# A change to a kernel

A Trainium2 kernel in raw Bass. Each change is traced through the code before it is run; then its result is given, and at the end why.

## The inputs

From the reference program:

~~~python
D_MODEL = 1024
BATCH = 1
SEQ = 128
DEPTH = 2
DEC_BATCH = 1
DEC_SEQ = 256
PAST_LEN = 128
GRID_W = 64
N_A_LAYERS = (DEPTH + 1) // 2
N_C_LAYERS = DEPTH // 2
MIX_W = D_MODEL
A_W = MIX_W // 2
HD_A = 64
H_A = A_W // HD_A
W_LORA = 64
A_LORA = 64
G_LORA = 128
A_COLS = 3 * A_W + 2 * W_LORA + 2 * A_LORA + G_LORA
B_W = MIX_W - A_W
H_B = 4
GD_B = B_W // H_B
CHUNK = 128
AB_COLS = A_COLS + 2 * B_W
CONV_W = 31
CONV_HALF = CONV_W // 2
N_KEYS = 128
N_EXPERTS = N_KEYS * N_KEYS
PEER_HEADS = 8
PEER_TOPK = 16
D_QUERY = 256
D_HALF = D_QUERY // 2
PEER_BLOCK = 128
EPS = 1e-6
LN_EPS = 1e-5
GN_EPS = 64e-5
kernel_name = 'hybrid_rwkv7_gmlp_conformer_peer_dit_step'
~~~

The reference program's inputs, by name, type and shape:

~~~text
x_prompt: float32 [1, 128, 1024]
x_sample: float32 [1, 256, 1024]
state_rwkv: float32 [1, 1, 2, 8, 64, 64]
c: float32 [1, 1024]
c_ctx: float32 [1024]
w_mod: float32 [2, 1024, 6144]
b_mod: float32 [2, 6144]
norm1: float32 [2, 1024]
norm2: float32 [2, 1024]
norm_f: float32 [1024]
w_in_ab: float32 [1, 1024, 2944]
mu_a: float32 [1, 1920]
w0: float32 [1, 2, 512]
w2: float32 [1, 2, 64, 512]
a0: float32 [1, 2, 512]
a2: float32 [1, 2, 64, 512]
g2: float32 [1, 128, 512]
k_k: float32 [1, 512]
k_a: float32 [1, 512]
r_k: float32 [1, 512]
lnx_g: float32 [1, 512]
lnx_b: float32 [1, 512]
lnv_g: float32 [1, 512]
lnv_b: float32 [1, 512]
w_s: float32 [1, 4, 128, 128]
b_s: float32 [1, 4, 128]
w_out_ab: float32 [1, 1024, 1024]
w_pw1: float32 [1, 1024, 2048]
b_pw1: float32 [1, 2048]
conv_k: float32 [1, 31, 1024]
conv_b: float32 [1, 1024]
lnc_g: float32 [1, 1024]
lnc_b: float32 [1, 1024]
w_pw2: float32 [1, 1024, 1024]
b_pw2: float32 [1, 1024]
w_query: float32 [2, 1024, 2048]
sub_keys: float32 [2, 2, 128, 128]
expert_u: float32 [2, 16384, 1024]
expert_v: float32 [2, 16384, 1024]
~~~

## The kernel

This version passes the check below. Parts that the changes do not touch are left out, as marked.

~~~python
from contextlib import ExitStack
import numpy as np
import concourse.bass as bass
from concourse import mybir
P = 128
D = 1024
DC = D // P
T_CTX, T_LAT = 128, 256
T = T_CTX + T_LAT
GROUPS = ((0, T_CTX), (T_CTX, T))
A_W = 512
HEAD = 64
NP_ = A_W // P
A_CH = 15
IN_CH = 23
# ... lines 16 to 26 left out
NK = 128
RING = 4
# ... lines 29 to 33 left out
SEQ_TILES = 16 + NK * 2
ALU = mybir.AluOpType
ACT = mybir.ActivationFunctionType
AX = mybir.AxisListType.X
F32 = mybir.dt.float32
F32R = mybir.dt.float32r
BF16 = mybir.dt.bfloat16
U32 = mybir.dt.uint32
EPS, LN_EPS, GN_EPS = 1e-6, 1e-5, 64e-5
DECAY = float(np.exp(-0.5))
LOWEST = -3.4e38
# ... lines 45 to 51 stand in the diff
    ("eye64", 64), ("keep", 2 * TS), ("ones", 128), ("mu", 15), ("w0", 8), ("a0", 8), ("k_k", 4), ("k_a", 4),
    ("r_k", 4), ("lnx_g", 4), ("lnx_b", 4), ("lnv_g", 4), ("lnv_b", 4), ("w2", A_W), ("a2", A_W), ("g2", A_W),
    ("w_sT", 4 * P), ("b_s", 4 * P),
    ("s0", 2 * NP_ * HEAD),
]
def offsets(entries):
    at, out = 0, {}
    for name, n in entries:
        out[name] = (at, n)
        at += n
# ... lines 62 to 70 stand in the diff
    _at += _n
N_DENSE0 = POS["peer0"]
N_DENSE = POS["peer1"] - SEQ_TILES
T_Q0, T_PW1, T_Q1 = N_DENSE0, N_DENSE0 + 16, N_DENSE + 16
EARLY = 2
def dense(n):
    return n + 1 - (SEQ_TILES if n >= POS["pw1"] else 0)
START = [("q", j) for j in range(16)] + [("u", j) for j in range(JQ)]
# ... lines 79 to 106 left out
MOD_COL = 448
# ... lines 108 to 135 left out
def build_trunk(nc, x_t, small_d, mixer_d, w_tiles, e_u, e_v, y_t, s_new):
    ctx = ExitStack()
    with ctx:
        def sb(name, cols, dt=F32):
            return ctx.enter_context(nc.sbuf_tensor(name, [P, cols], dt))
        def sem(name):
            return ctx.enter_context(nc.semaphore(name))
        x_sb = sb("x_sb", DC * T)
        x3 = x_sb[:, :].rearrange("p (c t) -> p c t", t=T)
        ring = sb("ring", RING * D)
# ... lines 146 to 152 stand in the diff
        ARENA = 44096 - NMIXER - DC * T - 4
        with ExitStack() as mixers:
            h_sb = mixers.enter_context(nc.sbuf_tensor("h_sb", [P, DC * T + 4], F32))
            smallm = mixers.enter_context(nc.sbuf_tensor("smallm", [P, NMIXER], F32))
            arena = mixers.enter_context(nc.sbuf_tensor("arena", [P, ARENA], F32))
        with ExitStack() as parts:
            parts.enter_context(nc.sbuf_tensor("before_parts", [P, DC * T + 4 + NMIXER + IN_AT], F32))
            in_split = parts.enter_context(nc.sbuf_tensor("in_split", [P, IN_SPLIT * 2 * D], F32R))
            in_h = parts.enter_context(nc.sbuf_tensor("in_h", [P, 2 * DC * T], F32R))
        assert IN_AT + IN_SPLIT * 2 * D + 2 * DC * T <= ARENA - MROW
        in_hp = in_h[:, :].rearrange("p (x c t) -> p x c t", x=2, t=T)
        h3 = h_sb[:, 0:DC * T].rearrange("p (c t) -> p c t", t=T)
        split = sb("split", SPLIT * 2 * D, F32R)
        h_parts = sb("h_parts", 2 * DC * T, F32R)
        hp4 = h_parts[:, :].rearrange("p (x c t) -> p x c t", x=2, t=T)
        coef_parts = sb("coef_parts", 2 * 2 * T, F32R)
        cp4 = coef_parts[:, :].rearrange("p (s x t) -> p s x t", s=2, t=T)
        routes_t = sb("routes_t", 2 * T)
        gate_t = sb("gate_t", 3 * T, BF16)
        hot_i = sb("hot_i", 2 * GRP * P, BF16)
        hot_j = sb("hot_j", GRP * JQ, BF16)
        hot_g = sb("hot_g", GRP * 3 * JQ, BF16)
        gate_sum = sb("gate_sum", GRP // 2 * JQ)
        QW = JQ * T
        gated = sb("gated", 2 * QW)
        bank = [ctx.enter_context(nc.psum_tensor("bank%d" % i, [P, 512], F32)) for i in range(8)]
        def sm(name, a=0, b=None):
            buf, at = (small, SM) if name in SM else (smallm, MX)
            o, n = at[name]
            return buf[:, o + a:o + (n if b is None else b)]
        def ar(o, n):
            assert o + n <= ARENA, (o, n)
            return arena[:, o:o + n]
        mod4 = modv[:, :].rearrange("p (l c g) -> p l c g", l=2, g=2)
        scale5 = scale[:, :].rearrange("p (l n c g) -> p l n c g", l=2, n=2, g=2)
        s_x = sem("x_landed")
# ... lines 189 to 195 left out
        row_ready = sem("mod_rows_evacuated")
        row_mm = sem("mod_rows_transposed")
# ... lines 198 to 213 left out
        silc_ready = sem("silc_ready")
        mod_ready = sem("mod_scale_ready")
        mod_added = sem("mod_bias_added")
# ... lines 217 to 238 left out
        st_rt = sem("stat_roots")
# ... lines 240 to 348 left out
        both = take(4096)
# ... lines 350 to 355 left out
        oh2 = both[:, 2048:4096].rearrange("p (h k a) -> p h k a", h=8, a=16)
        fv = take(T).rearrange("p (b h k) -> p b h k", b=3, k=16)
        fi = take(T).bitcast(U32).rearrange("p (b h k) -> p b h k", b=3, k=16)
        fa_u = take(T).bitcast(U32).rearrange("p (b h k) -> p b h k", b=3, k=16)
        fb_u = take(T).bitcast(U32).rearrange("p (b h k) -> p b h k", b=3, k=16)
        fa = take(T).rearrange("p (b h k) -> p b h k", b=3, k=16)
        fb = take(T).rearrange("p (b h k) -> p b h k", b=3, k=16)
# ... lines 363 to 369 stand in the diff
            return a[:, m, :].rearrange("p (r t) -> p r t", t=ROW)
        block = ctx.enter_context(nc.Block())
        @block.sync
        def _(sp):
            def put(n, src, free, count):
                if free is not None:
                    sp.wait_ge(free, count)
                sl = n % RING
                sp.dma_start(ring[:, sl * D:(sl + 1) * D], src).then_inc(w_land[sl], 16)
            def load(n, src):
# ... lines 380 to 384 left out
                elif m < POS["pw1"]:
                    put(n, src, lo_ready, m - N_DENSE0 + 1)
                elif m < POS["peer1"]:
                    put(n, src, dense_used, dense(m))
                else:
                    put(n, src, lo_ready, SEQ_TILES + m - POS["peer1"] + 1)
            def experts(l, wq):
                base = POS["peer%d" % l]
                E0 = SEQ_TILES * l
                for k, (kind, j) in enumerate(START):
                    load(base + k, w_tiles[wq + j] if kind == "q" else e_u[l, j])
                for first, uq, vq, _ in PHASES:
                    kinds = [(e_u, uq)] * (uq is not None) + [(e_v, vq)] * (vq is not None)
                    steps = 4 // len(kinds)
                    with sp.Fori(0, JQ // steps) as it:
                        for k in range(4):
                            src, q = kinds[k % len(kinds)]
                            j = val(it, steps, q * JQ + k // len(kinds))
                            put(base + first + k, src[l, bass.ds(j, 1), :, :].rearrange("o i d -> (o i) d"),
# ... lines 404 to 418 stand in the diff
                sp.dma_start(s_new[d].rearrange("q p i -> p q i"), sm("s0", d * 256, (d + 1) * 256)
                             .rearrange("p (q i) -> p q i", i=HEAD)).then_inc(s_out, 16)
            experts(0, T_Q0)
            for n in range(POS["pw1"], POS["peer1"]):
                load(n, w_tiles[n - POS["pw1"] + T_PW1])
            experts(1, T_Q1)
            for c in range(0, DC, 2):
                sp.wait_ge(y_ready, c + 2)
                sp.dma_start(y_t.rearrange("(c p) t -> p c t", p=P)[:, c:c + 2], ph[:, c:c + 2]).then_inc(s_out, 16)
            sp.wait_ge(s_out, 16 * (2 + DC // 2))
        @block.gpsimd
        def _(pool):
# ... lines 431 to 436 left out
            def rests(l):
                n0, e0 = POS["peer%d" % l], SEQ_TILES * l
                def rest(k, i=0):
                    r, p_ = (n0 + k) % RING, (e0 + k) % SPLIT
                    pool.wait_ge(hi_ready, val(i, 4, e0 + k + 1))
                    pool.tensor_tensor(split[:, (2 * p_ + 1) * D:(2 * p_ + 2) * D], ring[:, r * D:(r + 1) * D],
# ... lines 443 to 451 left out
                with pool.Fori(0, SEQ_TILES // 4 - 1) as it:
                    for k in range(4, 8):
                        rest(k, it)
            for m in range(IN_CH):
# ... lines 456 to 460 left out
                r, o = (POS["in"] + m) % RING * D, m % IN_SPLIT * 2 * D
                pool.wait_ge(in_hi, m + 1)
                pool.tensor_tensor(in_split[:, o + D:o + 2 * D], ring[:, r:r + D], in_split[:, o:o + D].bitcast(F32),
# ... lines 464 to 479 left out
        @block.scalar
        def _(act):
            st = Steps(act, a_step)
            norm_n = [0]
            def mod_evac(k):
                act.wait_ge(dense_used, dense(POS["mod%d" % k] + 7))
                if k >= 2:
# ... lines 487 to 493 stand in the diff
                r, p_ = n % RING, (SEQ_TILES * l + e) % SPLIT
                i = 0 if it is None else it
                act.wait_ge(w_land[r], val(i, 16, 16 * (n // RING + 1)))
                act.wait_ge(tile_used, val(i, 4, SEQ_TILES * l + e + 1))
                act.activation(split[:, 2 * p_ * D:(2 * p_ + 1) * D], ring[:, r * D:(r + 1) * D], ACT.Copy)\
                   .then_inc(hi_ready, 1)
            def in_round(m):
                n = POS["in"] + m
                act.wait_ge(w_land[n % RING], 16 * (n // RING + 1))
                o = m % IN_SPLIT * 2 * D
                act.activation(in_split[:, o:o + D], ring[:, n % RING * D:(n % RING + 1) * D], ACT.Copy)\
                   .then_inc(in_hi, 1)
            def norm_act(l, which, ready=None, count=None):
                u = norm_n[0]
                norm_n[0] += 1
                sq3, h3, root = norm_bufs(which)[:3]
                for c in range(DC):
                    if ready is not None:
                        act.wait_ge(ready, count(c))
# ... lines 513 to 518 stand in the diff
                        for m in range(IN_SPLIT):
                            in_round(m)
                    if which == 1 and l == 0:
                        act.wait_ge(s_out, 32)
                    if which == 1:
                        for e in range(EARLY):
                            round_tile(l, e)
                    for c in range(DC):
                        act.wait_ge(xn_ready, DC * u + c + 1)
                        a, b = GROUPS[1]
                        act.activation(h3[:, c, a:b], sq3[:, c, a:b], ACT.Identity,
                                       scale=scale5[:, l, which, c, 1:2],
                                       bias=mod4[:, l, 24 * which + c, 1:2]).then_inc(h_ready, 1)
                        if (l, which) == (0, 0):
                            act.wait_ge(h_ready, c + 1)
                            act.activation(in_hp[:, 0, c], h3[:, c], ACT.Copy).then_inc(in_h_hi, 1)
                        if which == 1:
                            act.wait_ge(h_ready, DC * (2 * l + 1) + c + 1)
# ... lines 537 to 546 stand in the diff
                act.wait_ge(dense_used, dense(POS["in"] + m))
                if m + IN_SPLIT < IN_CH:
                    in_round(m + IN_SPLIT)
                ps = bank[m % 4]
                if m < A_CH:
                    st.mark(act.activation(zp[:, m, 1:1 + T_CTX], ps[:, 0:T_CTX], ACT.Copy))
                    act.activation(zp[:, m, 1 + LAT0:1 + TS], ps[:, T_CTX:T], ACT.Copy).then_inc(z_evac, 1)
                else:
                    dst = gu[:, m - 15, :] if m < 19 else gv[:, m - 19, :]
                    act.activation(dst, ps[:, 0:T], ACT.Copy).then_inc(z_evac, 1)
            for g in range(4):
                act.wait_ge(st_in, g + 1)
                act.activation(gs[:, g, :], gc[:, g, :], ACT.Square).then_inc(act_ready, 1)
# ... lines 560 to 566 stand in the diff
            act.wait_ge(zs_ready, A_CH)
            act.wait_ge(gm_ev, 4)
            act.activation(th, zs[:, 12, :], ACT.Tanh).then_inc(act_ready, 1)
# ... lines 570 to 576 stand in the diff
            for d in range(2):
                if d == 1:
                    act.wait_ge(rw_mm, RW_AT[(0, "Y", 3)] + 1)
                else:
                    act.wait_ge(lw_sum, 1)
                for p in range(4):
                    act.wait_ge(lw_mm, 8 * d + 2 * p + 1)
                    act.activation(tmp1[:, p, :], bank[p][:, 0:TS], ACT.Sigmoid,
                                   bias=sm("w0", 4 * d + p, 4 * d + p + 1)).then_inc(lw_ev, 1)
                    act.wait_ge(lw_mm, 8 * d + 2 * p + 2)
                    act.activation(tmp2[:, p, :], bank[4 + p][:, 0:TS], ACT.Sigmoid,
                                   bias=sm("a0", 4 * d + p, 4 * d + p + 1)).then_inc(lw_ev, 1)
                act.wait_ge(lw_sum, 2 * d + 2)
                act.activation(rt_, tmp3, ACT.Exp, scale=-DECAY).then_inc(ex_ready, 1)
# ... lines 591 to 597 stand in the diff
                    act.wait_ge(rw_mm, j + 1)
                    ps = bank[j % 8]
                    if name == "VTOK":
                        dst = vtok[:, g * 512:(g + 1) * 512]
                    elif name == "BTOK":
                        dst = btok[:, g * 512:(g + 1) * 512]
                    elif name == "KTOK":
                        dst = ktok[:, g * 512:(g + 1) * 512]
# ... lines 606 to 613 left out
                    if name in ("X", "U"):
                        w = 256 * len(SCAN[d][g])
                        act.activation(dst[:, 0:w], ps[:, 0:w], ACT.Copy).then_inc(rw_evA, 1)
                    else:
                        act.activation(dst, ps[:, :], ACT.Copy).then_inc(rw_evA, 1)
            act.wait_ge(st_in, 5)
            act.activation(gq, gy, ACT.Square).then_inc(act_ready, 1)
            for p in range(4):
                act.wait_ge(st_mm, 12 + p + 1)
                act.activation(gmean[:, p, :], bank[4 + p][:, 0:TS], ACT.Sqrt, bias=epsb[:, 2:3]).then_inc(st_rt, 1)
            norm_act(0, 1, res_done, lambda c: c + 1)
            def peer_act(l):
                E0, U0, V0, M0 = SEQ_TILES * l, NK * l, NK * l, NK * l
                for e in range(EARLY, SPLIT):
                    round_tile(l, e)
                for e, (kind, j) in enumerate(START):
                    act.wait_ge(tile_used, E0 + e + 1 + SPLIT)
                    if kind == "q":
                        if j >= 2:
                            act.wait_ge(s_mm, 16 * l + j - 1)
                        act.activation(q_sb[:, j % 2, :], bank[j % 2][:, 0:T], ACT.Copy).then_inc(q_evac, 1)
# ... lines 635 to 642 left out
                for k in range(3):
                    act.wait_ge(route_t, 3 * l + k + 1)
                    act.activation(routeT[:, k, :] if k < 2 else gateT[:, 0, :], bank[2 + k][:, 0:T], ACT.Copy)\
                           .then_inc(route_e, 1)
                for first, uq, vq, gq_ in PHASES:
# ... lines 648 to 650 left out
                    def coef_hi(i, s):
                        v = val(i, steps, V0 + vq * JQ + s)
                        sl = s % 2
                        act.activation(cp4[:, sl, 0, :],
                                       buf4[:, vq % 2, bass.ds(val(i, steps, s), 1), :].rearrange("p o t -> p (o t)"),
                                       ACT.Copy).then_inc(chi, 1)
# ... lines 657 to 684 left out
                for b in range(3):
                    for hf in range(2):
                        act.activation(otok[:, b, hf * 512:(hf + 1) * 512], bank[2 * b + hf][:, :], ACT.Copy)\
                           .then_inc(out_evac, 1)
            def scores(l, j):
# ... lines 690 to 692 left out
                act.activation(sc_sb[:, j % 2, :, :], bank[2 + j % 2][:, 0:T].rearrange("p (b k) -> p b k", k=P),
                               ACT.Copy).then_inc(s_evac, 1)
            peer_act(0)
            norm_act(1, 0, out_used, lambda c: 2 * c + 2)
            for m in range(8):
                act.wait_ge(dense_used, dense(POS["pw1"] + 2 * m + 1))
# ... lines 699 to 701 left out
                act.activation(zc[:, m, 0, HALO + ROW:ROWP], zc[:, m, 1, HALO:2 * HALO], ACT.Copy)\
                   .then_inc(halo_done, 1)
                act.activation(zc[:, m, 1, 0:HALO], zc[:, m, 0, ROW:HALO + ROW], ACT.Copy).then_inc(halo_done, 1)
# ... lines 705 to 707 left out
                with act.Fori(0, POOL_TAPS // TAP_STEP) as it:
                    for t in range(TAP_STEP):
                        w = DVE_TAPS + t
                        act.activation(prod[:, m % 2, bass.ds(it * TAP_STEP + t, 1), :].rearrange(
                                           "p o (r t) -> p (o r) t", t=ROW),
                                       zc[:, m, :, bass.ds(it * TAP_STEP + w, ROW)], ACT.Copy,
                                       scale=small[:, bass.ds(it * (DC * TAP_STEP) + (SM["conv_k"][0] + DC * w + m),
                                                              1)]).then_inc(prod_ready, 1)
            mod_evac(10)
# ... lines 717 to 720 left out
            act.activation(lroot, bank[5][:, 0:T], ACT.Sqrt, bias=epsb[:, 1:2]).then_inc(st_rt, 1)
            for c in range(DC):
                act.wait_ge(st_in, 14 + c)
                act.activation(h3[:, c, :], accs[:, c, :], ACT.Silu, scale=sm("lnc_g", c, c + 1),
                               bias=sm("lnc_b", c, c + 1)).then_inc(conv_act, 1)
            mod_evac(11)
            for m in range(8):
                act.wait_ge(dense_used, dense(POS["pw2"] + m))
# ... lines 729 to 736 left out
        def _(pe):
# ... lines 738 to 740 left out
            def wt(n, c):
                o = (n % RING) * D + c * P
                return ring[:, o:o + P]
            def norm_pe(which=0):
                sq3 = norm_bufs(which)[0]
# ... lines 746 to 752 left out
                landed(n)
                for c in range(DC):
                    if ready is not None:
                        pe.wait_ge(ready, before + c + 1)
                    mm = pe.matmul(out, wt(n, c), rhs[c], start=(c == 0), stop=(c == DC - 1))
                mm.then_inc(dense_used, 1)
            hs = [h3[:, c, :] for c in range(DC)]
# ... lines 760 to 776 stand in the diff
                if k >= 1:
                    pe.wait_ge(mod_added, k)
# ... lines 779 to 792 stand in the diff
                pe.wait_ge(in_lo, m + 1)
                for c in range(DC):
                    if m == 0:
                        pe.wait_ge(in_h_lo, c + 1)
                    for x, y in PARTS:
                        o = (m % IN_SPLIT * 2 + x) * D + c * P
                        mm = pe.matmul(bank[m % 4][:, 0:T], in_split[:, o:o + P], in_hp[:, y, c, :],
                                       start=(c == 0 and x == 0 and y == 0), stop=(c == DC - 1 and x == 1))
                mm.then_inc(dense_used, 1)
            pe.wait_ge(z_evac, IN_CH)
            pe.wait_ge(s_mixer, 32)
            for g in range(4):
                pe.matmul(bank[g][:, 0:T], sm("mean_p"), gv[:, g, :], start=True, stop=True).then_inc(st_mm, 1)
            for g in range(4):
# ... lines 807 to 821 stand in the diff
                              start=True, stop=False)
# ... lines 823 to 837 stand in the diff
                q = slice(d * 64, d * 64 + 64)
                if d == 0:
                    pe.wait_ge(kk_rt, 4)
                else:
                    pe.wait_ge(rw_evA, RW_EV[RW_AT[(0, "U", 3)]][1])
                    pe.wait_ge(rw_evV, RW_EV[RW_AT[(0, "Y", 3)]][1])
                for p in range(4):
                    pe.matmul(bank[p][:, 0:TS], sm("w2", p * P, (p + 1) * P)[q], th[q], start=True, stop=True)\
                      .then_inc(lw_mm, 1)
# ... lines 847 to 856 stand in the diff
                        continue
                    if j >= 8:
                        who, cnt = RW_EV[j - 8]
                        pe.wait_ge(rw_evA if who == "A" else rw_evV, cnt)
                    ps = bank[j % 8]
                    def unit(a, w, hp):
                        return a[H(hp), g * 512 + w * 64:g * 512 + w * 64 + 64]
# ... lines 864 to 866 left out
                    if name in ("X", "U", "S", "Y"):
                        s = g
                        for ci, (chain, c) in enumerate(SCAN[d][s]):
                            which = 0 if chain == "lat" else 1
                            g3, w0 = c // 2, (c % 2) * 4
                            for p in range(4):
# ... lines 873 to 875 left out
                                for hp in range(2):
                                    hh = H(hp)
                                    out = ps[hh, col:col + 64]
                                    so = (which * 2 + s % 2) * 256 + p * 64
# ... lines 880 to 958 left out
            pe.wait_ge(st_rt, 8)
# ... lines 960 to 963 left out
            for m in range(RING):
                n = POS["out"] + m
# ... lines 966 to 968 left out
            for m in range(RING):
                for c in range(4):
                    if m == 0:
                        pe.wait_ge(mix_ready, c + 1)
                    mm = pe.matmul(bank[m][:, 0:T], wt(POS["out"] + m, c), ya3[:, c * T:(c + 1) * T], start=False,
# ... lines 974 to 976 left out
            for m in range(RING, 8):
                linear(POS["out"] + m, bank[m][:, 0:T], ys)
            norm_pe(1)
            pe.wait_ge(res_done, 8)
            def peer_pe(l):
                E0, U0, V0, M0 = SEQ_TILES * l, NK * l, NK * l, NK * l
# ... lines 983 to 991 left out
                def score(j):
# ... lines 993 to 996 left out
                    for b in range(3):
                        mm = pe.matmul(bank[2 + j % 2][:, b * P:(b + 1) * P], q_sb[:, j % 2, b * P:(b + 1) * P],
                                       sm("sk", (2 * l + c) * P, (2 * l + c + 1) * P), start=True, stop=True)
# ... lines 1000 to 1019 left out
                for k in range(3):
                    for b in range(3):
                        mm = pe.transpose(bank[2 + k][:, b * P:(b + 1) * P], routes[:, k, b, :], sm("ident"))
                    mm.then_inc(route_t, 1)
                for first, uq, vq, gq_ in PHASES:
# ... lines 1025 to 1027 left out
                    if vq == 0:
                        pe.wait_ge(gelu_done, U0 + 2 * JQ + 2)
                        pe.wait_ge(mult_done, M0 + JQ + 2)
                        for b in range(6):
                            pe.matmul(bank[b][:, :], sm("zeros"), x_sb[:, 0:512], start=True, stop=True)
# ... lines 1033 to 1055 left out
                    def values(e, sl):
                        for b in range(3):
                            for hf in range(2):
                                for x, y in PARTS:
                                    mm = pe.matmul(bank[2 * b + hf][:, :], cp4[:, sl, x, b * P:(b + 1) * P],
                                                   part(e, y, hf * 512, (hf + 1) * 512), start=False, stop=True,
                                                   skip_group_check=True)
# ... lines 1063 to 1087 left out
                for c in range(DC):
                    if c >= 2:
                        pe.wait_ge(out_used, 16 * l + 2 * c - 2)
                    for b in range(3):
                        mm = pe.transpose(bank[6 + c % 2][:, b * P:(b + 1) * P], otok[:, b, c * P:(c + 1) * P],
                                          sm("ident"))
# ... lines 1094 to 1100 left out
            for m in range(8):
                for w in range(2):
                    if m >= 2:
                        pe.wait_ge(glu_done, m - 1)
                    linear(POS["pw1"] + 2 * m + w, bank[2 * (m % 2) + w][:, 0:T], hs,
# ... lines 1106 to 1109 left out
            mod_rows(10)
# ... lines 1111 to 1117 left out
            mod_turn(10)
            mod_rows(11)
            pe.wait_ge(conv_act, 8)
            mod_turn(11)
            for m in range(8):
                if m >= 4:
                    pe.wait_ge(pw2_ev, m - 3)
                linear(POS["pw2"] + m, bank[m % 4][:, 0:T], hs)
# ... lines 1126 to 1130 left out
        def _(dve):
# ... lines 1132 to 1134 left out
            def bc(ap, shape):
                return ap.to_broadcast(shape)
            def norm_dve(l, which):
                sq3, h3, root, rstd = norm_bufs(which)
                final = which == 2
# ... lines 1140 to 1143 left out
                if final:
                    for c in range(DC):
                        dve.scalar_tensor_tensor(h3[:, c, :], x3[:, c, :], sm("norm_f", c, c + 1), rstd,
                                                 ALU.mult, ALU.mult).then_inc(y_ready, 1)
                    return
                dve.wait_ge(mod_ready, 2 * l + which + 1)
                a, b = GROUPS[0]
                first = st.n
                for c in range(DC + 1):
                    if c < DC:
                        st.mark(dve.tensor_tensor(sq3[:, c, :], x3[:, c, :], rstd, ALU.mult))
                    if c >= 1:
                        dve.wait_ge(v_step, first + c)
                        dve.tensor_scalar(h3[:, c - 1, a:b], sq3[:, c - 1, a:b], scale5[:, l, which, c - 1, 0:1],
                                          mod4[:, l, 24 * which + c - 1, 0:1], ALU.mult, ALU.add)\
                           .then_inc(xn_ready, 1)
            def mod_add(k):
                dve.wait_ge(row_mm, k + 1)
                o = MOD_COL
                dve.tensor_tensor(modv[:, 16 * k:16 * k + 16].rearrange("p (c g) -> p c g", g=2),
                                  bank[7][:, o:o + 16].rearrange("p (c g) -> p c g", g=2),
                                  sm("b_mod", 8 * k, 8 * k + 8).unsqueeze(2).to_broadcast([P, 8, 2]), ALU.add)\
                   .then_inc(mod_added, 1)
                dve.wait_ge(mod_added, k + 1)
                l, n = k // 6, k % 6 // 3
                if k % 3 == 1:
                    dve.scalar_tensor_tensor(
# ... lines 1171 to 1178 stand in the diff
            for m in range(A_CH):
                dve.wait_ge(z_evac, m + 1)
                t = zshift[:, m % 2, :]
                z = zp[:, m, 1:1 + TS]
                st.link(dve.tensor_tensor(t, zp[:, m, 0:TS], zp[:, m, 2:2 + TS], ALU.add))
                st.link(dve.scalar_tensor_tensor(t, t, 0.5, z, ALU.mult, ALU.subtract))
                dve.scalar_tensor_tensor(zs[:, m, :], t, sm("mu", m, m + 1), z, ALU.mult, ALU.add)\
                   .then_inc(zs_ready, 1)
            for g in range(4):
                dve.wait_ge(st_mm, g + 1)
                dve.tensor_tensor(gc[:, g, :], gv[:, g, :], bank[g][:, 0:T], ALU.subtract).then_inc(st_in, 1)
            for g in range(4):
                dve.wait_ge(st_rt, g + 1)
                st.link(dve.reciprocal(gs[:, g, :], gs[:, g, :]))
                st.link(dve.tensor_tensor(gc[:, g, :], gc[:, g, :], gs[:, g, :], ALU.mult))
# ... lines 1194 to 1207 stand in the diff
            dve.scalar_tensor_tensor(nkk, nkk, -1.0, tmp1, ALU.mult, ALU.mult).then_inc(lw_sum, 1)
            dve.memset(ysum[:, :, T_CTX:LAT0], 0.0)
            for d in range(2):
                dve.wait_ge(lw_ev, 8 * d + 8)
                step = 1 if d == 0 else -1
                for p in range(4):
                    ins = dve.tensor_tensor_scan(tmp3[:, p, ::step], sm("keep", d * TS, (d + 1) * TS)[:, ::step],
                                                 tmp1[:, p, ::step], 0.0, ALU.mult, ALU.add)
# ... lines 1216 to 1232 left out
                dve.wait_ge(ex_ready, 3 * d + 3)
                off = CHUNK - 1 if d == 0 else 0
                pC3 = pC.rearrange("p (c q) -> p c q", q=4)
                st.mark(dve.tensor_copy(pC3[:, 0:2, :], rt_[:, :, off:T_CTX:CHUNK].rearrange("p q c -> p c q")))
                st.mark(dve.tensor_copy(pC3[:, 2:6, :], rt_[:, :, LAT0 + off:TS:CHUNK].rearrange("p q c -> p c q")))
                st.mark(dve.tensor_tensor(bt_, bt_, kt_, ALU.mult))
                st.settle()
# ... lines 1240 to 1246 stand in the diff
                def band(lev):
                    o = (d * 6 + lev) * 64
                    return sm("bands", o, o + 64).unsqueeze(1).to_broadcast([P, 8, 64])
                for j, (dd, name, g, e) in enumerate(RW_JOBS):
                    if dd != d or e != "V":
                        continue
                    dve.wait_ge(rw_mm, j + 1)
# ... lines 1254 to 1278 left out
                    elif name == "S":
                        s = g
                        n = len(SCAN[d][s])
                        for ci, (chain, c) in enumerate(SCAN[d][s]):
                            which = 0 if chain == "lat" else 1
                            if chain == "ctx" and s == 1:
                                dst = sm("s0", d * 256, d * 256 + 256)
                            else:
                                dst = st4[:, which, (s + 1) % 2, :]
                            st.link(dve.tensor_tensor(dst, ps[:, ci * 256:(ci + 1) * 256], st4[:, which, s % 2, :],
                                                      ALU.add))
                            ins = dve.tensor_tensor(
                                dst.rearrange("p (q i) -> p q i", i=HEAD), dst.rearrange("p (q i) -> p q i", i=HEAD),
                                pC3[:, c, :].unsqueeze(2).to_broadcast([P, 4, HEAD]), ALU.mult)
# ... lines 1293 to 1323 left out
            for p in range(4):
                dve.wait_ge(st_rt, 4 + p + 1)
# ... lines 1326 to 1337 left out
            def residual(l, gate, c, src, done):
                for g, (a, b) in enumerate(GROUPS):
                    ins = dve.scalar_tensor_tensor(x3[:, c, a:b], src[:, a:b], mod4[:, l, gate + c, g:g + 1],
                                                   x3[:, c, a:b], ALU.mult, ALU.add)
# ... lines 1342 to 1344 left out
            for m in range(8):
                dve.wait_ge(dense_used, dense(POS["out"] + m))
# ... lines 1347 to 1368 left out
            def peer_dve(l):
# ... lines 1370 to 1378 left out
                for b in range(3):
                    st.link(dve.tensor_tensor(
                        cand.rearrange("p h (a k) -> p h a k", a=16),
                        sv5[:, b, :, 0, :].unsqueeze(3).to_broadcast([P, 8, 16, 16]),
                        sv5[:, b, :, 1, :].unsqueeze(2).to_broadcast([P, 8, 16, 16]), ALU.add))
# ... lines 1384 to 1386 left out
                dve.tensor_tensor(ge, fv, fv[:, :, :, 0:1].to_broadcast([P, 3, 8, 16]), ALU.subtract)\
# ... lines 1388 to 1395 left out
                pos = sm("iota", 0, 16).unsqueeze(1).unsqueeze(1).to_broadcast(shape)
                for b in range(3):
                    for oh, f, c in ((oh1, fa, 0), (oh2, fb, 1)):
                        st.mark(dve.tensor_tensor(oh, pos, f[:, b].unsqueeze(3).to_broadcast(shape), ALU.is_equal))
                    st.settle()
                    for oh, c in ((oh1, 0), (oh2, 1)):
                        st.mark(dve.tensor_tensor(oh, oh, sif5[:, b, :, c, :].unsqueeze(2).to_broadcast(shape),
# ... lines 1403 to 1411 left out
                dve.tensor_tensor(routes[:, 2].rearrange("p b (h k) -> p b h k", k=16), ge,
                                  gsum.to_broadcast([P, 3, 8, 16]), ALU.mult).then_inc(route, 1)
# ... lines 1414 to 1419 left out
                for first, uq, vq, gq_ in PHASES:
# ... lines 1421 to 1424 left out
                    def hots(i, s):
# ... lines 1426 to 1428 left out
                        dve.tensor_tensor(oh_i[:, s % 2], sm("iota").unsqueeze(1).to_broadcast([P, GRP, P]),
                                          routeT[:, 0, t].unsqueeze(2).to_broadcast([P, GRP, P]), ALU.is_equal)\
                           .then_inc(oh_ready, 1)
                        dve.wait_ge(oh_ready, val(i, 2 * steps, 2 * g + 1))
                        dve.tensor_tensor(oh_j, sm("iota", gq_ * JQ, (gq_ + 1) * JQ).unsqueeze(1)
                                          .to_broadcast([P, GRP, JQ]),
                                          routeT[:, 1, t].unsqueeze(2).to_broadcast([P, GRP, JQ]), ALU.is_equal)\
                           .then_inc(col_ready, 1)
                    def gated_cols(i, s):
                        t = bass.ds(val(i, steps * GRP, s * GRP), GRP)
                        dve.wait_ge(col_ready, val(i, steps, M0 + gq_ * JQ + s + 1))
                        dve.tensor_tensor(oh_g, oh_j.unsqueeze(2).to_broadcast([P, GRP, 3, JQ]),
                                          gateT[:, :, t].rearrange("p y t -> p t y").unsqueeze(3)
                                          .to_broadcast([P, GRP, 3, JQ]), ALU.mult).then_inc(oh_ready, 1)
# ... lines 1443 to 1532 left out
            dve.wait_ge(st_rt, 9)
# ... lines 1534 to 1536 left out
            mod_add(10)
            mod_add(11)
# ... lines 1539 to 1546 left out
def _constants():
    c = {}
    c["ident"] = np.eye(P)
    c["mean_d"] = np.full((P, P), 1.0 / D)
    c["mean_p"] = np.full((P, P), 1.0 / P)
    blk = (np.arange(P)[:, None] // HEAD == np.arange(P)[None, :] // HEAD) * 1.0
    c["head_sum"] = blk
    c["head_mean"] = blk / HEAD
    c["iota"] = np.tile(np.arange(P), (P, 1))
    s = (np.arange(P) % CHUNK)[:, None]
    t = np.arange(CHUNK)[None, :]
    c["strict"] = np.concatenate([s < t, s > t], 1)
    c["incl"] = np.concatenate([s <= t, s >= t], 1)
# ... lines 1560 to 1563 left out
            bands.append((lo // (2 * n) == hi // (2 * n)) & (lo // n % 2 == 0) & (hi // n % 2 == 1))
    c["bands"] = np.concatenate(bands, 1)
    c["eye64"] = (s == t)
    keep = np.ones((2, TS))
    for ch in range(NCH):
        keep[0, tcol(ch)] = 0
        keep[1, tcol(ch) + CHUNK - 1] = 0
    keep[:, T_CTX] = 0
# ... lines 1572 to 1577 stand in the diff
def _tiles(w):
    n = w.shape[1] // P
    return w.reshape(DC, P, n, P).transpose(2, 1, 0, 3).reshape(n, P, D)
def kernel(**inputs):
    import concourse.bacc as _bacc
    from concourse.bass_utils import run_bass_kernel_spmd as _run
    a = {k: np.asarray(v) for k, v in inputs.items()}
    sm = _constants()
    cc = np.concatenate
    sm["b_mod"] = cc([_cols(a["b_mod"][l]) for l in range(2)], 1)
    sm["norm1"] = cc([_cols(a["norm1"][l]) for l in range(2)], 1)
    sm["norm2"] = cc([_cols(a["norm2"][l]) for l in range(2)], 1)
    sm["norm_f"] = _cols(a["norm_f"])
    sm["mu"] = _cols(a["mu_a"][0])
    sm["w0"] = cc([_cols(a["w0"][0, d]) for d in range(2)], 1)
    sm["a0"] = cc([_cols(a["a0"][0, d]) for d in range(2)], 1)
    for k in ("k_k", "k_a", "r_k", "lnx_g", "lnx_b", "lnv_g", "lnv_b", "b_pw1", "conv_b", "lnc_g", "lnc_b", "b_pw2"):
        sm[k] = _cols(a[k][0])
    sm["conv_k"] = cc([_cols(a["conv_k"][0, w]) for w in range(CONV_W)], 1)
# ... lines 1597 to 1600 left out
    b_s = np.zeros((P, 4 * P), np.float32)
    b_s[0] = a["b_s"][0].reshape(-1)
    sm["b_s"] = b_s
    sm["sk"] = a["sub_keys"].transpose(3, 0, 1, 2).reshape(P, 4 * P)
    sm["s0"] = a["state_rwkv"][0, 0].reshape(2, NP_, 2, HEAD, HEAD).transpose(2, 4, 0, 1, 3).reshape(P, 2 * NP_ * HEAD)
    cv = cc([a["c_ctx"].reshape(1, D), a["c"].reshape(1, D)], 0)
    sm["cvec"] = cv.reshape(2, DC, P).transpose(2, 1, 0).reshape(P, 16)
    for k, n in SMALL + MIXER:
        assert sm[k].shape == (P, n), (k, sm[k].shape, n)
    small, mixer = (np.ascontiguousarray(cc([sm[k] for k, _ in part], 1)) for part in (SMALL, MIXER))
# ... lines 1611 to 1617 stand in the diff
    x_t = np.ascontiguousarray(cc([a["x_prompt"][0], a["x_sample"][0]], 0).T)
    arrays = {"x_t": x_t, "small": small, "mixer": mixer, "w_tiles": w, "e_u": e_u,
              "e_v": a["expert_v"].reshape(2, NK, NK, D)}
    nc = _bacc.Bacc("TRN2", target_bir_lowering=False, num_devices=1)
    ap = {k: nc.dram_tensor("in_" + k, v.shape, F32, kind="ExternalInput").ap() for k, v in arrays.items()}
    y_t = nc.dram_tensor("y_t", (D, T), F32, kind="ExternalOutput").ap()
    s_new = nc.dram_tensor("s_new", (2, NP_, P, HEAD), F32, kind="ExternalOutput").ap()
    build_trunk(nc, ap["x_t"], ap["small"], ap["mixer"], ap["w_tiles"], ap["e_u"],
# ... lines 1626 to 1629 left out
    return (np.ascontiguousarray(y[None, :T_CTX]), np.ascontiguousarray(y[None, T_CTX:]), np.ascontiguousarray(s))
~~~

## The check

Each version is built for the chip and then run in the instruction-level simulator with its race detector on. The run must end, and the outputs must be finite and agree with the reference within bounds. A version can fail by a data race, a semaphore race, a deadlock, NaN or inf, wrong values, a read of memory that it has not written, or a refusal by the build. The simulator fills memory that was never written with NaN and refuses most reads of bytes that still belong to an earlier tile. The race detector takes semaphore waits and drains, with what follows from them, as order. Queue order serves between TensorE's matmuls and transposes, except in the row-tile case below; on another engine it does not order a compute instruction's write after an earlier compute instruction's read, whatever the distance. It also counts as data races, when nothing orders them, two engines on one PSUM bank and 32-partition quadrant, reads included; two matmuls from different row tiles of one tiling mode into one bank and quadrant; and two Pool instructions in which different Q7 cores both read or both write the same 16 partitions, the cores being counted from each operand's start partition. A wait on an engine's compute instruction covers its earlier compute instructions. Most reads of SBUF or PSUM bytes last written under another tensor's name are refused, padding included.

## Change 1, to the kernel above

~~~diff
--- before.py
+++ after.py
@@ -45,7 +45,7 @@
 SMALL = [
     ("ident", 128), ("mean_d", 128), ("iota", 128), ("zeros", 128), ("b_mod", 96), ("norm1", 16), ("norm2", 16),
     ("norm_f", 8), ("b_pw1", 16), ("conv_k", 8 * CONV_W), ("conv_b", 8), ("lnc_g", 8), ("lnc_b", 8), ("b_pw2", 8),
-    ("sk", 2 * 2 * P), ("cvec", 16),
+    ("sk", 2 * 2 * P), ("cvec", 16), ("sel", 2),
 ]
 MIXER = [
     ("mean_p", 128), ("head_sum", 128), ("head_mean", 128), ("strict", 128), ("incl", 128), ("bands", 12 * 64),
@@ -62,9 +62,8 @@
     return out, at
 SM, NSMALL = offsets(SMALL)
 MX, NMIXER = offsets(MIXER)
-STREAM = [("mod%d" % _k, DC) for _k in range(6)] + [("in", IN_CH), ("mod6", DC), ("mod7", DC), ("mod8", DC),
-                                                ("mod9", DC), ("out", 8), ("peer0", SEQ_TILES), ("pw1", 16),
-                                                ("mod10", DC), ("mod11", DC), ("pw2", 8), ("peer1", SEQ_TILES)]
+STREAM = [("mod0", DC), ("mod1", DC), ("in", IN_CH)] + [("mod%d" % _k, DC) for _k in range(2, 10)] + [
+    ("out", 8), ("peer0", SEQ_TILES), ("pw1", 16), ("mod10", DC), ("mod11", DC), ("pw2", 8), ("peer1", SEQ_TILES)]
 POS, _at = {}, 0
 for _part, _n in STREAM:
     POS[_part] = _at
@@ -146,7 +145,6 @@
         small = sb("small", NSMALL)
         modv = sb("modv", 192)
         scale = sb("scale", 2 * 2 * 16)
-        silc = sb("silc", 16)
         epsb = sb("epsb", 4)
         IN_AT = 20032
         MROW = 2 * D
@@ -363,7 +361,12 @@
         ge = take(T).rearrange("p (b h k) -> p b h k", b=3, k=16)
         gsum = take(24).rearrange("p (b h k) -> p b h k", b=3, k=1)
         routes = take(3 * T).rearrange("p (k b x) -> p k b x", k=3, b=3)
-        mrow = arena[0:2, ARENA - MROW:ARENA]
+        mrow = arena[:, ARENA - MROW:ARENA]
+        silc = sm("cvec")
+        sil3 = silc.rearrange("p (c g) -> p c g", g=2)
+        nil = sm("zeros").bitcast(BF16)
+        def mod_bank(k, hf):
+            return bank[(2 if k < 2 else 0) + 2 * (k % 2) + hf]
         def norm_bufs(which):
             return ((sq3, h3, root, rstd), (psq, ph, proot, prstd), (fsq, ph, proot, prstd))[which]
         def row(a, m):
@@ -404,15 +407,14 @@
                                 lo_ready, val(it, 4, E0 + first + k - RING + 1))
             sp.dma_start(small[:, :], small_d).then_inc(s_small, 16)
             xd = x_t.rearrange("(c p) t -> p c t", p=P)
+            for c in (0, 4):
+                sp.dma_start(x3[:, c:c + 4], xd[:, c:c + 4]).then_inc(s_x, 16)
             half = NMIXER // 2
             for n in range(N_DENSE0):
                 load(n, w_tiles[n])
-                if n in (16, 24):
-                    c = 0 if n == 16 else 4
-                    sp.dma_start(x3[:, c:c + 4], xd[:, c:c + 4]).then_inc(s_x, 16)
-                if n == 32:
+                if n == POS["in"] + 8:
                     sp.dma_start(smallm[:, 0:half], mixer_d[:, 0:half]).then_inc(s_mixer, 16)
-                if n == 40:
+                if n == POS["in"] + 16:
                     sp.dma_start(smallm[:, half:], mixer_d[:, half:]).then_inc(s_mixer, 16)
             sp.wait_ge(rw_evV, RW_EV[RW_AT[(1, "S", 1)]][1])
             for d in range(2):
@@ -487,7 +489,7 @@
                     act.wait_ge(row_mm, k - 1)
                 for hf in range(2):
                     ins = act.activation(mrow[:, (k % 2) * D + hf * 512:(k % 2) * D + (hf + 1) * 512],
-                                         bank[2 * (k % 2) + hf][0:2, :], ACT.Copy)
+                                         mod_bank(k, hf)[:, :], ACT.Copy)
                 ins.then_inc(row_ready, 1)
             def round_tile(l, e, it=None):
                 n = POS["peer%d" % l] + e
@@ -513,6 +515,9 @@
                     act.activation(sq3[:, c, :], x3[:, c, :], ACT.Square).then_inc(sq_ready, 1)
                 act.wait_ge(ss_ready, u + 1)
                 act.activation(root, bank[0][:, 0:T], ACT.Sqrt, bias=epsb[:, 0:1]).then_inc(rt_ready, 1)
+                if (l, which) == (0, 0):
+                    mod_evac(0)
+                    mod_evac(1)
                 if which < 2:
                     act.wait_ge(mod_ready, 2 * l + which + 1)
                     if (l, which) == (0, 0):
@@ -537,10 +542,8 @@
                             act.activation(hp4[:, 0, c], ph[:, c], ACT.Copy).then_inc(hi_h, 1)
             act.sem_inc(gelu_done, 2)
             act.wait_ge(s_small, 16)
-            act.activation(silc[:, :], sm("cvec"), ACT.Silu).then_inc(silc_ready, 1)
+            act.activation(silc, silc, ACT.Silu).then_inc(silc_ready, 1)
             act.wait_ge(pool_init, 6)
-            for k in range(6):
-                mod_evac(k)
             act.wait_ge(s_x, 32)
             norm_act(0, 0)
             for m in range(IN_CH):
@@ -560,7 +563,8 @@
             for g in range(4):
                 act.wait_ge(st_mm, 4 + g + 1)
                 act.activation(gs[:, g, :], bank[4 + g][:, 0:T], ACT.Sqrt, bias=epsb[:, 1:2]).then_inc(st_rt, 1)
-            mod_evac(6)
+            mod_evac(2)
+            mod_evac(3)
             for g in range(4):
                 act.wait_ge(gm_t, g + 1)
                 act.activation(gtok[:, g * T:(g + 1) * T], bank[g][:, 0:T], ACT.Copy).then_inc(gm_te, 1)
@@ -570,7 +574,8 @@
             act.activation(sg, zs[:, 14, :], ACT.Sigmoid).then_inc(act_ready, 1)
             act.wait_ge(kk_sq, 1)
             act.activation(tmp2, nkk, ACT.Square).then_inc(act_ready, 1)
-            mod_evac(7)
+            mod_evac(4)
+            mod_evac(5)
             for p in range(4):
                 act.wait_ge(kk_ss, p + 1)
                 act.activation(tmp1[:, p, :], bank[p][:, 0:TS], ACT.Sqrt).then_inc(kk_rt, 1)
@@ -591,7 +596,8 @@
                 act.activation(kt_, tmp3, ACT.Exp, scale=DECAY).then_inc(ex_ready, 1)
                 act.wait_ge(lw_sum, 2 * d + 3)
                 act.activation(at_, tmp1, ACT.Exp, scale=-DECAY).then_inc(ex_ready, 1)
-                mod_evac(8 + d)
+                mod_evac(6 + 2 * d)
+                mod_evac(7 + 2 * d)
                 for j, (dd, name, g, e) in enumerate(RW_JOBS):
                     if dd != d or e != "A":
                         continue
@@ -760,17 +766,20 @@
             pe.sem_inc(tok_mm, 2)
             pe.sem_inc(tile_used, SPLIT)
             pe.wait_ge(silc_ready, 1)
-            sil = silc[:, :].rearrange("p (c g) -> p c g", g=2)
             def mod_rows(k):
                 if k >= 2:
                     pe.wait_ge(row_ready, k - 1)
+                for hf in range(2):
+                    pe.matmul(mod_bank(k, hf)[:, :], nil[:, 0:P], nil.unsqueeze(1).to_broadcast([P, 2, 2 * P]),
+                              start=True, stop=True)
                 for c in range(DC):
                     n = POS["mod%d" % k] + c
                     landed(n)
                     for hf in range(2):
                         o = (n % RING) * D + hf * 512
-                        mm = pe.matmul(bank[2 * (k % 2) + hf][0:2, :], sil[:, c, :], ring[:, o:o + 512],
-                                       start=(c == 0), stop=(c == DC - 1))
+                        g = 32 * (2 * (c % 2) + (hf + c // 2) % 2)
+                        mm = pe.matmul(mod_bank(k, hf)[g:g + 2, :], sil3[:, c, :], ring[:, o:o + 512],
+                                       start=False, stop=True, skip_group_check=True)
                     mm.then_inc(dense_used, 1)
             def mod_turn(k):
                 pe.wait_ge(row_ready, k + 1)
@@ -779,14 +788,13 @@
                 for c in range(8):
                     o = MOD_COL + 2 * c
                     mm = pe.matmul(bank[7][:, o:o + 2], mrow[:, (k % 2) * D + c * P:(k % 2) * D + (c + 1) * P],
-                                   sm("ident", 0, 2)[0:2], start=True, stop=True)
+                                   sm("sel"), start=True, stop=True)
                 mm.then_inc(row_mm, 1)
-            for k in range(6):
-                mod_rows(k)
-                if k >= 1:
-                    mod_turn(k - 1)
-            mod_turn(5)
             norm_pe()
+            mod_rows(0)
+            mod_rows(1)
+            mod_turn(0)
+            mod_turn(1)
             for m in range(IN_CH):
                 if m >= 4:
                     pe.wait_ge(z_evac, m - 3)
@@ -807,15 +815,21 @@
                 pe.wait_ge(act_ready, g + 1)
                 pe.matmul(bank[4 + g][:, 0:T], sm("mean_p"), gs[:, g, :], start=True, stop=True).then_inc(st_mm, 1)
             pe.wait_ge(st_in, 4)
-            mod_rows(6)
-            pe.wait_ge(row_ready, 7)
+            mod_rows(2)
+            mod_rows(3)
+            pe.wait_ge(row_ready, 4)
             for g in range(4):
                 pe.wait_ge(gm_norm, g + 1)
                 for b in range(3):
                     mm = pe.transpose(bank[g][:, b * P:(b + 1) * P], gc[:, g, b * P:(b + 1) * P], sm("ident"))
                 mm.then_inc(gm_t, 1)
+            pe.wait_ge(st_rt, 4)
+            mod_turn(2)
+            mod_turn(3)
             for g in range(4):
                 pe.wait_ge(gm_te, g + 1)
+                if g == 3:
+                    pe.wait_ge(mod_added, 4)
                 for b in range(3):
                     out = bank[4 + g][:, b * P:(b + 1) * P]
                     pe.matmul(out, gtok[:, g * T + b * P:g * T + (b + 1) * P], sm("w_sT", g * P, (g + 1) * P),
@@ -823,15 +837,16 @@
                     mm = pe.matmul(out, sm("ones")[0:1], sm("b_s", g * P, (g + 1) * P)[0:1], start=False,
                                    stop=True)
                 mm.then_inc(gm_mm, 1)
-            mod_rows(7)
+            mod_rows(4)
+            mod_rows(5)
             pe.wait_ge(act_ready, 7)
             pe.wait_ge(gm_ev, 4)
-            pe.wait_ge(row_ready, 8)
+            pe.wait_ge(row_ready, 6)
             for p in range(4):
                 pe.matmul(bank[p][:, 0:TS], sm("head_sum"), tmp2[:, p, :], start=True, stop=True).then_inc(kk_ss, 1)
-            mod_turn(6)
-            mod_turn(7)
-            pe.wait_ge(mod_added, 8)
+            mod_turn(4)
+            mod_turn(5)
+            pe.wait_ge(mod_added, 6)
             def H(hp):
                 return slice(hp * 64, hp * 64 + 64)
             for d in range(2):
@@ -847,10 +862,12 @@
                     pe.matmul(bank[4 + p][:, 0:TS], sm("a2", p * P, (p + 1) * P)[q], zs[q, 13, :], start=True,
                               stop=True).then_inc(lw_mm, 1)
                 pe.wait_ge(lw_ev, 8 * d + 8)
-                mod_rows(8 + d)
-                mod_turn(8 + d)
+                mod_rows(6 + 2 * d)
+                mod_rows(7 + 2 * d)
+                mod_turn(6 + 2 * d)
+                mod_turn(7 + 2 * d)
                 pe.wait_ge(sc_ready, d + 1)
-                pe.wait_ge(mod_added, 9 + d)
+                pe.wait_ge(mod_added, 8 + 2 * d)
                 eye = sm("eye64")
                 for j, (dd, name, g, e) in enumerate(RW_JOBS):
                     if dd != d:
@@ -1171,8 +1188,8 @@
                         scale5[:, l, n], mod4[:, l, 24 * n + 8:24 * n + 16], 1.0,
                         sm("norm%d" % (n + 1), 8 * l, 8 * l + 8).unsqueeze(2).to_broadcast([P, 8, 2]),
                         ALU.add, ALU.mult).then_inc(mod_ready, 1)
-            for k in range(6):
-                mod_add(k)
+            mod_add(0)
+            mod_add(1)
             norm_dve(0, 0)
             dve.wait_ge(pool_init, 3)
             dve.wait_ge(s_mixer, 32)
@@ -1194,14 +1211,17 @@
                 dve.tensor_scalar(gc[:, g, :], gc[:, g, :], sm("lnv_g", g, g + 1), sm("lnv_b", g, g + 1),
                                   ALU.mult, ALU.add).then_inc(gm_norm, 1)
             for g in range(4):
+                if g == 0:
+                    mod_add(2)
+                    mod_add(3)
                 dve.wait_ge(gm_mm, g + 1)
                 dve.tensor_tensor(yb[:, g, :], gu[:, g, :], bank[4 + g][:, 0:T], ALU.mult).then_inc(gm_ev, 1)
             dve.wait_ge(zs_ready, A_CH)
             for p in range(4):
                 ins = dve.tensor_scalar(nkk[:, p, :], zs[:, 4 + p, :], sm("k_k", p, p + 1), None, ALU.mult)
             ins.then_inc(kk_sq, 1)
-            mod_add(6)
-            mod_add(7)
+            mod_add(4)
+            mod_add(5)
             dve.wait_ge(kk_rt, 4)
             st.link(dve.tensor_scalar(tmp1, tmp1, 1e-12, None, ALU.max))
             st.link(dve.reciprocal(tmp1, tmp1))
@@ -1240,7 +1260,8 @@
                 dve.tensor_tensor(rt_, rt_, zs[:, 0:4, :], ALU.mult)
                 dve.tensor_tensor(kt_, kt_, tmp2, ALU.mult)
                 dve.tensor_tensor(at_, at_, nkk, ALU.mult).then_inc(sc_ready, 1)
-                mod_add(8 + d)
+                mod_add(6 + 2 * d)
+                mod_add(7 + 2 * d)
                 strict = sm("strict", 64 * d, 64 * d + 64).unsqueeze(1).to_broadcast([P, 8, 64])
                 incl = sm("incl", 64 * d, 64 * d + 64).unsqueeze(1).to_broadcast([P, 8, 64])
                 eye = sm("eye64").unsqueeze(1).to_broadcast([P, 8, 64])
@@ -1572,6 +1593,7 @@
     c["keep"] = np.tile(keep.reshape(1, -1), (P, 1))
     c["zeros"] = np.zeros((P, P))
     c["ones"] = np.ones((P, P))
+    c["sel"] = (np.arange(P)[:, None] % 32 == np.arange(2)[None, :])
     return {k: np.asarray(v, np.float32) for k, v in c.items()}
 def _cols(v):
     return v.reshape(-1, P).T
@@ -1611,7 +1633,7 @@
     pw1 = _tiles(a["w_pw1"][0])
     pw1 = pw1.reshape(2, 8, P, D).transpose(1, 0, 2, 3).reshape(16, P, D)
     mod = [a["w_mod"][l].reshape(DC, P, 6, D).transpose(2, 0, 1, 3).reshape(48, P, D) for l in range(2)]
-    w = cc([mod[0], _tiles(a["w_in_ab"][0]), mod[1][0:32], _tiles(a["w_out_ab"][0]),
+    w = cc([mod[0][0:16], _tiles(a["w_in_ab"][0]), mod[0][16:48], mod[1][0:32], _tiles(a["w_out_ab"][0]),
             _tiles(a["w_query"][0]), pw1, mod[1][32:48], _tiles(a["w_pw2"][0]),
             _tiles(a["w_query"][1])], 0)
     e_u = np.ascontiguousarray(a["expert_u"].reshape(2, NK, NK, DC, P).transpose(0, 2, 4, 3, 1)).reshape(2, NK, P, D)
~~~

### Trace

1. Hunks in order.
- `SMALL` gains `("sel", 2)`.
- `STREAM` becomes mod0, mod1, in, mod2..mod9, out, with the rest as before.
- The `silc` buffer goes.
- `mrow` spans 128 partitions; `silc`, `sil3`, `nil` and `mod_bank` are new.
- SP: the x loads move forward, and the mixer loads sit at in+8 and in+16.
- ACT: `mod_evac` copies whole banks; k=0,1 go inside `norm_act(0, 0)`, and pairs 2/3, 4/5, 6/7, 8/9 go later.
- PE: a zeroing matmul per bank, column-tiled accumulation, `sel` in `mod_turn`, and the same pair placement.
- DVE: `mod_add` in the same pairs.
- Host: `sel` constant and a new order of `w`.

2. Space. `small` grows by 8 bytes per partition and `silc` frees 64. `ARENA` does not depend on `NSMALL`, so the overlay through `before_parts` keeps its offsets. Closed.

3. Stream against host order. POS: mod0 0, mod1 8, in 16, mod2 39, mod6 71, out 103, peer0 16+23+64+8 = 111, as before. Host: `mod[0][0:16]` (16), in (23), `mod[0][16:48]` (mod2..5), `mod[1][0:32]` (mod6..9), out. These agree. PE increments `dense_used` in the order rows 0, 1, in, rows 2, 3, then 4, 5, then 6, 7 (d=0), 8, 9 (d=1), out. That is stream order, so `dense(n) = n+1` still names the right tile. The first branches of `load` are left out; the visible `dense` and `m` forms match this order.

4. `silc` in place: `act.activation(silc, silc, ACT.Silu)` after `s_small` 16. PE waits `silc_ready` 1, so `sil3`, `mean_d` and `zeros` are all landed for PE. No other printed reader of `cvec` exists. Closed.

5. Are the zeroing operands legal? `nil` is [128,256] bf16 over `zeros`. lhsT is [128,128] bf16 and rhs broadcasts to [128,2,256], which is 512 columns, one full bank. Bits of zero are zero in bf16. Both operands are 2-byte and the output is fp32. A stride-0 middle dim on a moving operand is an ordinary element step. The Trainium skill's SBUF page takes partitions from dim 0 only, and dim 0 is one row here. Whether the builder accepts a 3-D rhs beside a 2-D out, or a size-changing `bitcast`, is not shown; it remains a small risk.

6. Do the partial sums land right? `g = 32*(2*(c%2) + (hf + c//2)%2)`:
- c=0: hf0 at 0, hf1 at 32.
- c=1: 64, 96.
- c=2: (hf+1)%2 gives 32, 0.
- c=7: (hf+3)%2 with 64 base gives 96, 64.

Each bank half gets every c once, in one of four quadrants, at rows g and g+1. The output starts at 0/32/64/96, all legal column tiles. K is 128 throughout, so there is one row tile and no row-tile conflict. The zeroing matmul has `start=True`, which by the Trainium skill's PSUM page clears the bank's bits and then sets them on all written columns in all four quadrants. The later `start=False` matmuls therefore add to zero. All 128 rows hold finite data, so the ACT copy meets no NaN.

7. `mod_turn`: out[m,j] = sum over p of mrow[p,m]·sel[p,j], with `sel` 1 where p%32 == j. Rows 0, 32, 64, 96 sum to group 0 and rows 1, 33, 65, 97 to group 1. That is the full contraction. `sel` lies in `small`, loaded by one DMA. Closed.

8. First trip. PE runs `norm_pe()` into bank 0. ACT takes squares, then the square root from bank 0, then evacs 0 and 1. Meanwhile PE writes banks 2,3 (k=0) and 4,5 (k=1), apart from bank 0, because `mod_bank` adds 2 for k<2. `mod_evac(0)` waits `dense_used` 8 and k=1 waits 16. `mod_turn(0)` waits `row_ready` 1; `mod_turn(1)` also waits `mod_added` 1. DVE's `mod_add(0)` gives 1; `mod_add(1)` needs `row_mm` 2 and then gives `mod_ready` 1. ACT waits `mod_ready` 1 only after both evacs, so there is no cycle. DVE's `norm_dve` follows, with `rt_ready` already raised. In tile 0 writes bank 0 after `row_ready` 2, which covers the earlier ACT square root; tiles 2 and 3 reuse banks 2,3 after the same wait.

9. Could the mixer load hang? The load of n=24 waits on in tile 4, and n=32 on in tile 12. Up to there PE needs only `in_lo`, `in_h_lo` and `z_evac`, and ACT's evacuation waits on `dense_used`. DVE's `s_mixer` wait comes after `norm_dve`, so the printed in loop does not need DVE any more. x arrives before ACT's `s_x` 32. Closed on the printed lines.

10. Pair 2/3. PE waits `st_in` 4, so DVE has read banks 0..3. `mod_rows(2)` waits `row_ready` 1 and takes banks 0,1; `mod_rows(3)` waits 2 and takes 2,3. ACT does the four square roots, then evacs 2 and 3, which wait `row_mm` 1 and 2, both met. PE waits `row_ready` 4 before transposing into banks 0..3. Is bank 7 free for `mod_turn(2)`? It last held variance g=3, read by ACT; `pe.wait_ge(st_rt, 4)` closes that. `mod_turn(3)` waits `mod_added` 3, from DVE's `mod_add(2)`, which stands before DVE's `gm_mm` wait. At g=3, `pe.wait_ge(mod_added, 4)` guards bank 7 against DVE's read. No race, no cycle.

11. Pair 4/5. Banks 0..3 held transposes; PE has waited `gm_te` 1..4, so ACT has read them. The evacs wait `row_mm` 3 and 4, met. PE's `kk_ss` matmuls into 0..3 wait `row_ready` 6. `mod_turn(4)` on bank 7 follows `gm_ev` 4. `mod_add(4)` and `(5)` stand before DVE's `kk_rt` wait, and PE waits `mod_added` 6 before the d=0 matmuls reach bank 7. `mod_add(4)` raises `mod_ready` to 2, for norm (0,1).

12. Pairs in the d loop. d=0: `lw_ev` 8 frees all banks; rows 6,7 wait `row_ready` 5,6; ACT evacs wait `row_mm` 5,6; turn 6 waits `row_ready` 7 and `mod_added` 6, turn 7 waits 8 and 7; the final wait is 8+0 = 8. d=1: rows 8,9, `row_ready` 7,8, `mod_added` up to 10. ACT reaches the evacs after the `ex_ready` chain, which needs only DVE; DVE posts `sc_ready` before its `mod_add`s. The RW jobs start after banks 0..3 are evacuated and bank 7 is read. `mod_add(7)` gives `mod_ready` 3, for norm (1,0).

13. Pair 10/11. `mod_bank` gives 0,1 and 2,3, as the old formula. Writes now cover all quadrants, but the earlier readers of those banks are whole-partition reads, so an order sufficient for quadrant 0 is sufficient for the rest. The surrounding PE lines are left out. Counts: `row_ready` 9, `row_mm` 9, `mod_added` 10, met from step 12.

14. `mrow` in 128 rows: do other buffers own rows 2..127? The printed assert keeps `in_split` and `in_h` below `ARENA - MROW`. The extent of the `take` calls is left out, though any full-height buffer there would already have met rows 0..1. Every mrow column half is written by ACT before `mod_turn` reads it; slot reuse waits `row_mm` k-1.

15. Weighing. No count, bank or value fault appears. The riskiest new access is `mod_turn(2)` and `mod_turn(3)` into bank 7 between variance and gMLP output; `pe.wait_ge(st_rt, 4)` and `pe.wait_ge(mod_added, 4)` close it. The remaining doubt is the builder's view of the broadcast rhs and of column tile 96. The forecast is a pass.

Verdict before the run: it passes the check (chance of passing: 83 in 100).

### Result

The version passed the check. It also gave the right result on a Trainium2 chip.

## Why change 1 passed

A near version failed with a data race:

~~~text
PsumBankConflict: PSUM bank conflict (core 0): DVE READ(bank7) and the earlier PE WRITE(bank7) both use PSUM bank 7, partitions 0-31, and nothing orders them: the earlier instruction is PE instruction #60 and engine DVE is only synchronized with PE instructions through #52.
Prior Instruction I-4580 :  PE Matmult out=[dt.float32@bank7_set+478:[[512, 128], [1, 2]]] in=[dt.float32@small_set+1472:[[1474, 128], [1, 2]], dt.float32@arena_set+35391:[[35519, 128], [1, 128]]] start_tensor_calc=True stop_tensor_calc=True tile_size=(128, 128) tile_position=(0, 0)  update:S[mod_rows_transposed]++1
[cut]
~~~

From that version to this one:

~~~diff
--- before.py
+++ after.py
@@ -784,8 +784,8 @@
             def mod_turn(k):
                 pe.wait_ge(row_ready, k + 1)
-                if k >= 2:
-                    pe.wait_ge(mod_added, k - 1)
+                if k >= 1:
+                    pe.wait_ge(mod_added, k)
                 for c in range(8):
-                    o = MOD_COL + 16 * (k % 2) + 2 * c
+                    o = MOD_COL + 2 * c
                     mm = pe.matmul(bank[7][:, o:o + 2], mrow[:, (k % 2) * D + c * P:(k % 2) * D + (c + 1) * P],
                                    sm("sel"), start=True, stop=True)
@@ -829,4 +829,6 @@
             for g in range(4):
                 pe.wait_ge(gm_te, g + 1)
+                if g == 3:
+                    pe.wait_ge(mod_added, 4)
                 for b in range(3):
                     out = bank[4 + g][:, b * P:(b + 1) * P]
@@ -1175,5 +1177,5 @@
             def mod_add(k):
                 dve.wait_ge(row_mm, k + 1)
-                o = MOD_COL + 16 * (k % 2)
+                o = MOD_COL
                 dve.tensor_tensor(modv[:, 16 * k:16 * k + 16].rearrange("p (c g) -> p c g", g=2),
                                   bank[7][:, o:o + 16].rearrange("p (c g) -> p c g", g=2),
~~~

The easiest break is bank 7, where PE writes transposed rows while DVE may still be adding the previous part. `mod_turn(1)` follows `mod_turn(0)` directly on PE. This version waits `pe.wait_ge(mod_added, k)`, so part 1 cannot be written before DVE's add of part 0 has finished.

The near version waited `mod_added, k - 1`, and only from k=2. It relied on `MOD_COL + 16 * (k % 2)` to keep the two parts in different columns. The message's write starts at +478, which is 448 + 16 + 14: an odd k with c=7, carrying the `mod_rows_transposed` increment. DVE was synchronized through #52, eight instructions before #60, the length of one turn. Counting 8 norm matmuls (`norm_pe` is left out), 2 × 18 for the rows and 8 per turn gives 52 and 60. So the pair is likely `mod_add(0)`'s read against `mod_turn(1)`.

The rule comes from the check and from the Trainium skill's PSUM page: two engines conflict by bank and 32-partition quadrant, and disjoint columns do not help. `pe.wait_ge(mod_added, 4)` guards DVE's read in `mod_add(3)` the same way against the g=3 output into bank 7. Lacking that line alone is not run.

The trace in hindsight. The forecast was right. Steps 8 and 10 decided it: step 8 cites the wait on `mod_added` 1, and step 10 closes bank 7 through `st_rt` 4 and `mod_added` 4. Step 8 uses its wait only to exclude a cycle and does not say that it keeps PE off the bank DVE reads, which is the near version's likely failing pair. Step 15 names the later turns as riskiest; they share the hazard.

The recounted stream positions, quadrants and semaphore counts hold.

Step 9 leans on left-out branches of `load`, step 13 on left-out PE lines, and step 14 on the `take` extents. The result settles the doubts about the broadcast operand and the tile at partition 96: the build accepted both, and the chip run was right.

To carry over. When small matmul results share one PSUM bank in turn, check that each new write waits for the other engine's read of the previous result; separate columns of the same bank and quadrant give no protection.
